# A change to a kernel

A Trainium2 kernel in Tile for eight cores. Each change is traced through the code before it is run; then its result is given, and at the end why.

## The inputs

From the reference program:

~~~python
D_MODEL = 2048
BATCH = 1
SEQ = 256
DEPTH = 2
GRID_W = 64
CTX_LEN = 256
N_BRANCH = 4
BRANCH_W = 512
HEAD_DIM = 64
NA_HEADS = BRANCH_W // HEAD_DIM
NA_WIN_ROWS = 8
NA_WIN_COLS = 16
POOL_SIZES = (2, 4, 8, 16)
POOL_GROUP = BRANCH_W // len(POOL_SIZES)
GQA_Q_HEADS = BRANCH_W // HEAD_DIM
GQA_KV_HEADS = 2
Q_BLOCK = 128
ROPE_THETA = 10000.0
CONV_WIDTH = 31
EPS = 1e-6
PROJ_PARTS = (
    ("a_k", BRANCH_W), ("a_v", BRANCH_W),
    ("c_k", GQA_KV_HEADS * HEAD_DIM), ("c_v", GQA_KV_HEADS * HEAD_DIM),
    ("a_q", BRANCH_W), ("c_q", BRANCH_W),
    ("a_gate", BRANCH_W), ("b_in", BRANCH_W), ("b_gate", BRANCH_W),
    ("c_gate", BRANCH_W), ("d_glu", 2 * BRANCH_W), ("d_gate", BRANCH_W),
    ("merge", N_BRANCH * D_MODEL),
)
KV_COLS = 2 * BRANCH_W + 2 * GQA_KV_HEADS * HEAD_DIM
IN_COLS = sum(w for _, w in PROJ_PARTS)
kernel_name = "hybrid_parallel_gated_diffusion_block"
_drawn_inputs = setup_float32
def setup_float32(seed: int = 0) -> dict:
    key = jax.random.key(0)
    ks = jax.random.split(key, 24)
    f = jnp.float32
    nrm = lambda k, shape, s: jax.random.normal(k, shape, f) * s
    return {
        "x": nrm(ks[0], (BATCH, SEQ, D_MODEL), 1.0),
        "c": nrm(ks[1], (BATCH, D_MODEL), 1.0),
        "ctx": nrm(ks[2], (BATCH, CTX_LEN, D_MODEL), 1.0),
        "c_ctx": nrm(ks[3], (D_MODEL,), 1.0),
        "w_ada": nrm(ks[4], (DEPTH, D_MODEL, 3 * D_MODEL), D_MODEL ** -0.5),
        "b_ada": nrm(ks[5], (DEPTH, 3 * D_MODEL), 0.01),
        "g_pre": 1.0 + nrm(ks[6], (DEPTH, D_MODEL), 0.05),
        "g_post": 1.0 + nrm(ks[7], (DEPTH, D_MODEL), 0.05),
        "w_in": nrm(ks[8], (DEPTH, D_MODEL, IN_COLS), D_MODEL ** -0.5),
        "na_rpb": nrm(ks[9], (DEPTH, NA_HEADS, 2 * NA_WIN_ROWS - 1, 2 * NA_WIN_COLS - 1), 0.1),
        "pool_w": nrm(ks[10], (DEPTH, len(POOL_SIZES), POOL_GROUP, POOL_GROUP), POOL_GROUP ** -0.5),
        "pool_scale": 1.0 + nrm(ks[11], (DEPTH, BRANCH_W), 0.1),
        "q_norm": 1.0 + nrm(ks[12], (DEPTH, HEAD_DIM), 0.05),
        "k_norm": 1.0 + nrm(ks[13], (DEPTH, HEAD_DIM), 0.05),
        "conv_w": nrm(ks[14], (DEPTH, CONV_WIDTH, BRANCH_W), CONV_WIDTH ** -0.5),
        "conv_b": nrm(ks[15], (DEPTH, BRANCH_W), 0.01),
        "conv_ln_g": 1.0 + nrm(ks[16], (DEPTH, BRANCH_W), 0.05),
        "conv_ln_b": nrm(ks[17], (DEPTH, BRANCH_W), 0.01),
        "conv_pw": nrm(ks[18], (DEPTH, BRANCH_W, BRANCH_W), BRANCH_W ** -0.5),
        "w_branch": nrm(ks[19], (DEPTH, N_BRANCH, BRANCH_W, D_MODEL), BRANCH_W ** -0.5),
        "w_out": nrm(ks[20], (DEPTH, D_MODEL, D_MODEL), D_MODEL ** -0.5),
    }
def setup_float32(seed=0):
    import zlib
    import numpy as np
    out = dict(_drawn_inputs(seed))
    spreads = {}
    factors = {'b_ada': 3.121,
     'na_rpb': 8.0,
     'q_norm': 8.0,
     'k_norm': 8.0,
     'conv_b': 8.0,
     'conv_ln_g': 2.957,
     'conv_ln_b': 8.0}
    for name, (base, spread) in spreads.items():
        noise = np.random.default_rng([zlib.crc32(name.encode()), seed]).standard_normal(out[name].shape)
        drawn = base * np.exp(spread * noise) if base else spread * noise
        out[name] = __import__('jax').numpy.asarray(drawn.astype(out[name].dtype))
    for name, factor in factors.items():
        out[name] = (out[name] * factor).astype(out[name].dtype)
    return out
def setup_inputs():
    return {k: jnp.asarray(v).astype(jnp.bfloat16) for k, v in setup_float32(0).items()}
~~~

## The kernel

This version passes the check below. Parts that the changes do not touch are left out, as marked.

~~~python
import sys
import numpy as np
import ml_dtypes
from concourse import mybir
import concourse.bass as bass
BF = mybir.dt.bfloat16
F32 = mybir.dt.float32
I32 = mybir.dt.int32
AF = mybir.ActivationFunctionType
OP = mybir.AluOpType
AX = mybir.AxisListType
EPS = 1e-6
GRID = 64
def input_shard_spec():
    return {}
def _consts():
    p = np.arange(128)
    cb = np.zeros((128, 384), np.float32)
    cb[:, 0:128] = np.eye(128)
    cb[:, 128:256] = (p[:, None] // 64 == p[None, :] // 64) / 512.0
    cb[:, 256:384] = np.eye(128) + np.roll(np.eye(128), 64, axis=1)
    cf = np.zeros((128, 512), np.float32)
# ... lines 23 to 26 left out
    C = np.zeros((256, 64), np.float32)
    S = np.zeros((256, 64), np.float32)
# ... lines 29 to 51 left out
def kernel(tc, ins, outs):
    nc = tc.nc
    V, A, G, T = nc.vector, nc.scalar, nc.gpsimd, nc.tensor
# ... lines 55 to 68 left out
    GRP = [list(range(8))]
# ... lines 70 to 73 left out
    ade = nc.dram_tensor("ade", [8, 2048], F32)
    brow = nc.dram_tensor("brow", [2, 7, 64 * 127], BF)
    from contextlib import ExitStack
    with ExitStack() as st:
        P1 = st.enter_context(tc.sbuf_pool(name="p1", bufs=1))
        PB = st.enter_context(tc.sbuf_pool(name="pb", bufs=3))
        P2 = st.enter_context(tc.sbuf_pool(name="p2", bufs=2))
        PJ = st.enter_context(tc.psum_pool(name="pj", bufs=2))
        SY = st.enter_context(tc.psum_pool(name="sy", bufs=2))
        TP = st.enter_context(tc.psum_pool(name="tp", bufs=1))
        MS = st.enter_context(tc.psum_pool(name="ms", bufs=1))
        MG = st.enter_context(tc.psum_pool(name="mg", bufs=2))
        def ps(pool, shape, dt=F32):
            fr = sys._getframe(1)
            nm = fr.f_code.co_name + "".join(str(fr.f_locals.get(k, "")) for k in ("l", "s", "which"))
            return pool.tile(shape, dt, name="ps_" + nm, tag="t_" + pool.name)
        def ld(dst, src, eng=None):
            return (eng or sy).dma_start(out=dst, in_=src)
        def mm(o, l, r, first, last):
            T.matmul(o, lhsT=l, rhs=r, start=first, stop=last)
        identf = P1.tile([128, 128], F32, name="identf")
        cbt = P1.tile([128, 384], BF, name="cbt_s")
        ld(cbt[:], cb_d[:, :], nc.scalar)
        cft = P1.tile([128, 512], F32, name="cft_s")
        ident = cbt[:, 0:128]
        blkln = cbt[:, 128:256]
        rt = []
        for l in range(2):
            r = P1.tile([128, 128], BF, name=f"rt{l}")
            G.memset(r[:], 0.0)
            rt.append(r)
        wfill = P1.tile([128, 512], BF, name="wfill", tag="jk")
        V.memset(wfill[:], 0.0)
        rc = P1.tile([128, 128], BF, name="rc")
        G.memset(rc[:], 0.0)
        rc2 = P1.tile([128, 128], BF, name="rc2")
        nh_ = P1.tile([128, 4], F32, name="nh")
# ... lines 111 to 114 left out
        ld(rc[16:32, :], c_ctx[:].rearrange("(k p) -> k p", p=128), ae)
        def ldrow(r, nm, l, of, eng=None):
            off = o256 if eng is None else a256
            ld(rc[r:r + 2, :] if r < 40 else rc2[r:r + 2, :],
               ins[nm][l, ds(off + of, 256)].rearrange("(k p) -> k p", p=128), eng)
# ... lines 120 to 123 left out
        xts = [P1.tile([128, 2, 2048], BF, name=f"xt{s}", tag=("wb", "GA")[s]) for s in range(2)]
        xt = lambda i: xts[i // 2][:, i % 2, :]
        w_ada = ins["w_ada"]
        st.enter_context(tc.manual_schedule(engines={mybir.EngineType.SP}))
        man = st.enter_context(ExitStack())
        man.enter_context(tc.manual_schedule(engines={mybir.EngineType.SP, mybir.EngineType.PE}))
        def load_ada(l, of, nm, tag, nk=4):
            wa = P1.tile([128, 16, 256], BF, name=nm, tag=tag)
            for k0 in range(0, 16, nk):
                ld(wa[:, k0:k0 + nk, :],
                   w_ada[l, k0 * 128:(k0 + nk) * 128, ds(o256 + of, 256)].rearrange("(k p) c -> p k c", p=128))
            return wa
# ... lines 136 to 140 left out
        def wslice(l, off, n):
            return w_in[l, :, ds(off, n)].rearrange("(k p) c -> p k c", p=128)
        GSPEC = {
# ... lines 144 to 153 left out
        def loadw(l, g, gate=None):
            n, parts = GSPEC[g]
            w = P1.tile([128, 16, n], BF, name=f"w_{g}{l}", tag=f"w_{g}")
            if gate is not None:
                V.tensor_copy(w[0:1, 0, 0:1], gate)
            for c0, off, wd in parts:
                nk = {64: 8, 128: 8, 256: 4}[wd]
                for k0 in range(0, 16, nk):
                    ld(w[:, k0:k0 + nk, c0:c0 + wd],
                       w_in[l, k0 * 128:(k0 + nk) * 128, ds(off(), wd)].rearrange("(k p) c -> p k c", p=128))
            return w
        W = {}
# ... lines 166 to 168 left out
        L = [dict(), dict()]
        def load_small(l):
            d = L[l]
            two = lambda a, n: a.unsqueeze(1).broadcast_to([n, 2, 64])
            row = lambda a, b: rt[l][a:b, :].rearrange("r (h p) -> r h p", h=2)
            ld(row(48, 63), ins["conv_w"][l, 0:30, ds(o64, 64)].rearrange("(j s) c -> j s c", s=2))
            ld(rt[l][63:64, 0:64], ins["conv_w"][l, 30:31, ds(o64, 64)])
            ld(row(64, 72), two(ins["conv_ln_g"][l, :].rearrange("(r p) -> r p", p=64), 8))
            ld(row(72, 80), two(ins["conv_ln_b"][l, :].rearrange("(r p) -> r p", p=64), 8))
            ld(row(80, 81), two(ins["conv_b"][l:l + 1, ds(o64, 64)], 1))
            ld(row(81, 82), two(ins["pool_scale"][l:l + 1, ds(o64, 64)], 1))
        def load_small2(l):
            d = L[l]
            d["pw"] = pw = P1.tile([128, 8, 64], BF, name=f"pw{l}", tag="pw")
            d["plw"] = plw = P1.tile([128, 128], BF, name=f"plw{l}", tag="plw")
            d["gn"] = gn = P1.tile([128, 2, 64], BF, name=f"gn{l}", tag="gn")
            ld(gn[:, 0, :], ins["k_norm"][l:l + 1, :].broadcast_to([128, 64]))
            ld(gn[:, 1, :], ins["q_norm"][l:l + 1, :].broadcast_to([128, 64]))
            ld(plw[:].rearrange("p (h c) -> p h c", h=2),
               ins["pool_w"][l].rearrange("g k c -> (g k) c")[ds(ogr, 128), ds(ohalf, 64)].unsqueeze(1).broadcast_to([128, 2, 64]))
            for hh in range(2):
                ld(pw[hh * 64:hh * 64 + 64, :, :], ins["conv_pw"][l, :, ds(o64, 64)].rearrange("(r p) c -> p r c", p=64))
        def load_rpb(l, step, eng):
            d = L[l]
            if step == 0:
                d["lr"] = lr = P1.tile([64, 7, 127], BF, name=f"lr{l}", tag="lsq")
# ... lines 195 to 198 left out
            else:
                d["bt"] = bt = P1.tile([128, 8, 64], BF, name=f"bt{l}", tag="bt")
# ... lines 201 to 203 left out
        def prep_small(l, need_c):
            d = L[l]
            tp = ps(TP, [128, 128], BF)
            T.transpose(tp[:], rt[l][:], ident)
            ct = P1.tile([128, 128], F32, name=f"ct{l}")
            d["ct"] = ct
            V.tensor_copy(ct[:, 48:96], tp[:, 48:96])
            D2 = P1.tile([128, 16, 128], BF, name=f"D2{l}", tag="D2")
            for eng, a, b in ((V, 0, 10), (G, 10, 16)):
                eng.tensor_tensor(out=D2[:, a:b], in0=cbt[:, 256:384].unsqueeze(1).broadcast_to([128, b - a, 128]),
                                  in1=ct[:, 48 + a:48 + b].unsqueeze(2).broadcast_to([128, b - a, 128]), op=OP.mult)
            d["D2"] = D2
        def prep_small2(l):
            d = L[l]
            bias = P1.tile([128, 2, 4, 64], BF, name=f"bias{l}", tag="bias")
            for qt in range(2):
                V.tensor_tensor(out=bias[:, qt], in0=d["bt"][:, 3 - 2 * qt:7 - 2 * qt, :],
                                in1=cft[:, 384:448].unsqueeze(1).broadcast_to([128, 4, 64]), op=OP.add)
            d["bias"] = bias
            gn = P1.tile([128, 2, 64], F32, name=f"gnf{l}", tag="gnf")
            V.tensor_copy(gn[:, 0, :], d["gn"][:, 0, :])
            V.tensor_scalar(out=gn[:, 1, :], in0=d["gn"][:, 1, :], scalar1=0.125, scalar2=None, op0=OP.mult)
            Cg = P1.tile([128, 2, 2, 64], F32, name=f"Cg{l}", tag="Cg")
            Sg = P1.tile([128, 2, 2, 64], F32, name=f"Sg{l}", tag="Sg")
            V.tensor_tensor(out=Cg[:], in0=cft[:, 128:256].rearrange("p (t d) -> p t d", t=2).unsqueeze(2).broadcast_to([128, 2, 2, 64]),
                            in1=gn[:].unsqueeze(1).broadcast_to([128, 2, 2, 64]), op=OP.mult)
            gr = gn[:].rearrange("p k (a h i) -> p (k a) h i", a=2, h=2)
            sc = cft[:, 256:384].rearrange("p (t a h i) -> p t a h i", t=2, a=2, h=2)
            for tt in range(2):
                for k in range(2):
                    for h in range(2):
                        V.tensor_tensor(
                            out=Sg[:, tt, k, :].rearrange("p (a h i) -> p a h i", a=2, h=2)[:, :, h, :],
                            in0=sc[:, tt, :, h, :],
                            in1=gn[:, k, :].rearrange("p (a h i) -> p a h i", a=2, h=2)[:, :, 1 - h, :], op=OP.mult)
            d.update(gnf=gn, Cg=Cg, Sg=Sg)
        def loadb(l):
            wb = P1.tile([128, 2, 8, 256], BF, name=f"wb{l}", tag="wb")
            for pr, lo, hi in ((0, 0, 1), (1, 3, 2)):
                for hh, br in ((0, lo), (1, hi)):
                    for r0 in (0, 4):
                        ld(wb[hh * 64:hh * 64 + 64, pr, r0:r0 + 4],
                           ins["w_branch"][l, br, r0 * 64:r0 * 64 + 256, ds(o256, 256)].rearrange("(r p) c -> p r c", p=64))
            return wb
        def loado(l):
            wo = P1.tile([128, 2, 2048], BF, name=f"wo{l}", tag="wo")
            for k in range(2):
                for q in range(4):
                    ld(wo[:, k, q * 512:(q + 1) * 512], ins["w_out"][l, ds(o256 + 128 * k, 128), q * 512:(q + 1) * 512])
            return wo
        AB = P1.tile([128, 8, 8], F32, name="AB")
        CV = {}
        for key in ((0, 0), (0, 1)):
            CV[key] = P1.tile([128, 8, 128], BF, name="cv%d%d" % key, tag="cv%d" % key[1])
        big = lambda nm: PB.tile([128, 8, 512], BF, name=nm, tag="big")
        OG, ZA, HX = {}, {}, {}
        OG[0, 0], OG[0, 1], ZA[0, 0] = big("og00"), big("og01"), big("za00")
        tp = ps(TP, [128, 128], BF)
        T.transpose(tp[:], rc[:], ident)
        c0 = P1.tile([128, 40], F32, name="c0")
        V.tensor_copy(c0[:], tp[:, 0:40])
        th0 = P1.tile([128, 32], F32, name="th0")
# ... lines 266 to 268 left out
        scv = P1.tile([128, 16, 4], BF, name="scv")
        thk = th0[:].rearrange("p (v k) -> p k v", v=2)
        V.tensor_copy(scv[:, :, 0:2], thk)
        V.tensor_tensor(out=scv[:, :, 2:4], in0=thk, in1=scv[:, :, 0:2], op=OP.subtract)
        V.tensor_scalar(out=c0[:, 36:38], in0=c0[:, 36:38], scalar1=1.0, scalar2=None, op0=OP.add)
        xT = [P1.tile([128, 16, 256], BF, name=f"xT{s}", tag=f"xT{s}") for s in range(2)]
        rs = P1.tile([128, 4], F32, name="rs0")
        def prenorm(i):
            ss = P1.tile([128, 1], F32, name=f"ss{i}")
            junk = P1.tile([128, 2048], BF, name="junk", tag="mg%d" % (i % 2))
            if i % 2 == 0:
                A.activation(out=junk[:], in_=xt(i), func=AF.Square, accum_out=ss[:])
            else:
                V.scalar_tensor_tensor(out=junk[:], in0=xt(i), scalar=1.0, in1=xt(i),
                                       op0=OP.mult, op1=OP.mult, accum_out=ss[:])
            V.tensor_scalar(out=ss[:], in0=ss[:], scalar1=1.0 / 2048, scalar2=EPS, op0=OP.mult, op1=OP.add)
            G.tensor_tensor(out=rs[:, i:i + 1], in0=ss[:], in1=nhalf, op=OP.pow)
            V.tensor_scalar(out=xt(i), in0=xt(i), scalar1=rs[:, i:i + 1], scalar2=None, op0=OP.mult)
            for h in range(2):
                tq = ps(PJ, [128, 8, 128], BF)
                for j in range(8):
                    T.transpose(tq[:, j, :], xt(i)[:, (h * 8 + j) * 128:(h * 8 + j + 1) * 128], ident)
                o = xT[i // 2][:, h * 8:(h + 1) * 8, (i % 2) * 128:(i % 2) * 128 + 128]
                if h == 0:
                    V.tensor_copy(o, tq[:])
                else:
                    A.copy(o, tq[:])
        def adamm_mm(pa, was, j0, j1):
            for j in range(j0, j1):
                for kt in range(16):
                    mm(pa[:, j, :], was[j // 2][:, kt, (j % 2) * 128:(j % 2) * 128 + 128], scv[:, kt, :], kt == 0, kt == 15)
        def warm(n):
            p = ps(SY, [128, 512])
            for _ in range(n):
                mm(p[:], ident, wfill[:], True, True)
        def adamm_ev(pa, n):
            r = P1.tile([128, n, 2, 2], F32, name=f"ar{n}", tag="ar")
            V.tensor_copy(r[:], pa[:].rearrange("p j (a v) -> p j a v", a=2))
            V.tensor_tensor(out=r[:, :, 0], in0=r[:, :, 0], in1=r[:, :, 1], op=OP.add)
            return r
        def adamm(was, n):
            pa = ps(MG, [128, n, 4])
            adamm_mm(pa, was, 0, n)
            return adamm_ev(pa, n)
        pa_ps = ps(MG, [128, 4, 4])
        adamm_mm(pa_ps, wa0, 0, 2)
        prenorm(0)
# ... lines 316 to 318 left out
        abl = P1.tile([128, 2, 2, 2], F32, name="abl")
        for t in range(2):
            V.tensor_scalar(out=abl[:, t, 0, :], in0=pa[:, 2 + t, 0, :], scalar1=c0[:, 36 + t:37 + t],
                            scalar2=c0[:, 32 + t:33 + t], op0=OP.add, op1=OP.mult)
            V.tensor_scalar(out=abl[:, t, 1, :], in0=pa[:, t, 0, :], scalar1=c0[:, 34 + t:35 + t],
                            scalar2=None, op0=OP.add)
        col = st.enter_context(ExitStack())
        ccx = {}
        nsem = [0]
        def open_col(shared):
            col.close()
            ccx["cc"] = col.enter_context(tc.collective(replica_groups=GRP, shared_outs=shared, sems=len(shared) + 4))
            nsem[0] = 0
        open_col([AB[:], ade[:, :], CV[0, 0][:], CV[0, 1][:], OG[0, 0][:], OG[0, 1][:], ZA[0, 0][:]])
        def xchg(dst, src, pat, a2a=False):
            cc = ccx["cc"]
            s_ = cc.sems[nsem[0]]
            nsem[0] += 1
            kw = dict(rearrange=pat) if a2a else dict(repeat=pat)
            inc = cc.remote_dma_broadcast_einops(dst, src, remote_sem=s_, **kw)
            cc.wait_inc(s_, inc, acquire=[dst])
        xchg(AB[:], abl[:].rearrange("p a b c -> p (a b c)"), "R p f -> S p R f")
# ... lines 341 to 344 left out
        load_rpb(0, 0, sy)
        W[0, "qk"] = loadw(0, "qk")
        load_small(0)
        W[0, "tm"] = loadw(0, "tm")
# ... lines 349 to 353 left out
        PM = P1.tile([128, 2, 256], BF, name="PM")
        ld(PM[:], pm_d[:, :].rearrange("(g t) s -> g t s", t=256)[ds(pid // 2, 1)].rearrange("g (t p) s -> p (g t) s", p=128))
        G.memset(rc2[:], 0.0)
        for k, (l, of) in enumerate(ada2):
# ... lines 358 to 360 left out
        def modulate(s):
            lastv = lasta = lastg = None
            for kt in range(16):
                r, t = kt // 2, kt % 2
# ... lines 365 to 369 left out
                elif kt % 4 == 3:
                    lasta = A.activation(out=o, in_=o, func=AF.Identity, scale=a_, bias=b_)
                else:
                    lastv = V.tensor_scalar(out=o, in0=o, scalar1=a_, scalar2=b_, op0=OP.mult, op1=OP.add)
            return lastv, lasta, lastg
        def rhsT(l, s):
            if l == 0:
                return lambda kt: xT[s][:, kt, :]
            h = HX[s][:].rearrange("p S (k t) -> p S k t", k=16)
            return lambda kt: h[:, :, kt, :]
        def lhsTok(l, s):
            if l == 0:
                return lambda kt, tt: xT[s][:, kt, tt * 128:tt * 128 + 128]
            hc = st_(l, s).get("hc") or copy_hc(s)[0]
            return lambda kt, tt: hc[:, kt, tt * 128:tt * 128 + 128]
        def copy_hc(s):
            hc = P1.tile([128, 16, 256], BF, name=f"hc{s}", tag="wa")
            src = lambda tt: HX[s][:, tt * 4:tt * 4 + 4, :].rearrange("p S (k t) -> p S k t", k=16)
            dst = lambda tt: hc[:, :, tt * 128:tt * 128 + 128].rearrange("p k (S t) -> p S k t", S=4)
            a = V.tensor_copy(dst(0), src(0))
            b = A.copy(dst(1), src(1))
            st_(1, s)["hc"] = hc
            return hc, a, b
        def projT(l, s, o, w, c0_):
            f = rhsT(l, s)
            oo = o if l == 0 else o.rearrange("p (a b) -> p a b", b=32)
            for kt in range(16):
                last = T.matmul(oo, lhsT=w[:, kt, c0_:c0_ + 128], rhs=f(kt), start=kt == 0, stop=kt == 15)
            return last
        S = {}
        def st_(l, s):
            return S.setdefault((l, s), {})
        def layer_tiles(l):
            d = L[l]
            d["KT"] = P1.tile([128, 512], BF, name=f"KT{l}", tag="KT")
            G.memset(d["KT"][64:128, :], 0.0)
            d["KC"] = P1.tile([128, 512], BF, name=f"KC{l}", tag="KC")
            d["VU"] = P1.tile([128, 4, 256], BF, name=f"VU{l}", tag="VU")
            for s in range(2 if l == 0 else 1):
                aq = P1.tile([128, 256], BF, name=f"aq{l}{s}", tag=f"aq{s}")
                cq = P1.tile([128, 2, 256], BF, name=f"cq{l}{s}", tag=f"cq{s}")
                G.memset(aq[64:128, :], 0.0)
                U = P1.tile([128, 288], BF, name=f"U{l}{s}", tag=f"U{s}")
                G.memset(U[:], 0.0)
                st_(l, s).update(aq=aq, cq=cq, U=U)
        def do_glu(l, s, part=None):
            if part in (None, 0):
                st_(l, s)["glup"] = ps(PJ, [128, 256])
                last = projT(l, s, st_(l, s)["glup"][:], W[l, "glu"], 0)
            if part == 0:
                return last
            p = st_(l, s)["glup"]
            U = st_(l, s)["U"]
            th = P1.tile([64, 256], F32, name="gth", tag="sq")
            A.activation(out=th[:], in_=p[64:128, :], func=AF.Tanh, scale=0.5)
            V.scalar_tensor_tensor(out=U[0:64, 15:271], in0=th[:], scalar=1.0, in1=p[0:64, :],
                                   op0=OP.add, op1=OP.mult)
            V.tensor_copy(U[64:128, 14:270], U[0:64, 15:271])
        def do_qk(l, s, kv_only=False):
            p = ps(PJ, [128, 256])
            projT(l, s, p[:], W[l, "qk"], 0)
            if not kv_only:
                V.tensor_scalar(out=st_(l, s)["aq"][0:64, :], in0=p[0:64, :], scalar1=0.125, scalar2=None, op0=OP.mult)
            V.tensor_copy(L[l]["KT"][0:64, s * 256:(s + 1) * 256], p[64:128, :])
        def do_tm(l, s, kv_only=False):
            d = L[l]
            f = lhsTok(l, s)
            n = 256 if kv_only else 384
            qk = P1.tile([128, 2, 128], F32, name="qk", tag="qk")
            for tt in range(2):
                p = ps(PJ, [128, 384])
                for kt in range(16):
                    last = T.matmul(p[:, 0:n], lhsT=f(kt, tt), rhs=W[l, "tm"][:, kt, 0:n], start=kt == 0, stop=kt == 15)
                A.copy(qk[:, tt, :], p[:, 0:128])
                A.copy(d["VU"][:, s * 2 + tt, 0:n - 128], p[:, 128:n])
            sq = P1.tile([128, 4, 64], F32, name="sq", tag="sq")
            q4 = qk[:].rearrange("p t (k d) -> p (t k) d", k=2)
            G.tensor_tensor(out=sq[:], in0=q4, in1=q4, op=OP.mult)
            ms = P2.tile([128, 4], F32, name="qms", tag="qms")
            V.tensor_reduce(out=ms[:], in_=sq[:], axis=AX.X, op=OP.add)
            V.tensor_scalar(out=ms[:], in0=ms[:], scalar1=1.0 / 64, scalar2=EPS, op0=OP.mult, op1=OP.add)
            rr = P2.tile([128, 4], F32, name="qrr", tag="qrr")
            G.tensor_tensor(out=rr[:], in0=ms[:], in1=nh_[:], op=OP.pow)
            r1 = P1.tile([128, 4, 64], F32, name="r1", tag="r1")
            if s == 0:
                V.tensor_tensor(out=r1[:], in0=q4, in1=d["Cg"][:].rearrange("p t k d -> p (t k) d"), op=OP.mult)
                r2 = P1.tile([128, 4, 64], F32, name="r2", tag="r2")
                v8 = lambda a: a.rearrange("p t (a h i) -> p (t a) h i", a=2, h=2)
                for h in range(2):
                    V.tensor_tensor(out=v8(r2[:])[:, :, h, :], in0=v8(q4)[:, :, 1 - h, :],
                                    in1=v8(d["Sg"][:].rearrange("p t k d -> p (t k) d"))[:, :, h, :], op=OP.mult)
                V.tensor_tensor(out=r1[:], in0=r1[:], in1=r2[:], op=OP.add)
            else:
                V.tensor_tensor(out=r1[:].rearrange("p (t k) d -> p t k d", t=2),
                                in0=q4.rearrange("p (t k) d -> p t k d", t=2),
                                in1=d["gnf"][:].unsqueeze(1).broadcast_to([128, 2, 2, 64]), op=OP.mult)
            V.tensor_tensor(out=r1[:], in0=r1[:], in1=rr[:].unsqueeze(2).broadcast_to([128, 4, 64]), op=OP.mult)
            r1v = r1[:].rearrange("p (t k) d -> p t k d", t=2)
            q6 = P2.tile([128, 2, 6, 64], BF, name="q6", tag="q6")
            qb = r1v[:, :, 1:2, :].broadcast_to([128, 2, 2, 64])
            A.copy(q6[:, :, 0, :], r1v[:, :, 0, :])
            G.tensor_tensor(out=q6[:, :, 1, :], in0=r1v[:, :, 0, :], in1=q6[:, :, 0, :], op=OP.subtract)
            if not kv_only:
                V.tensor_copy(q6[:, :, 2:4, :], qb)
                V.tensor_tensor(out=q6[:, :, 4:6, :], in0=qb, in1=q6[:, :, 2:4, :], op=OP.subtract)
            tq = ps(TP, [128, 3, 256], BF)
            ne = 1 if kv_only else 3
            for e_ in range(ne):
                for tt in range(2):
                    T.transpose(tq[:, e_, tt * 128:(tt + 1) * 128], q6[:, tt, 2 * e_:2 * e_ + 2, :].rearrange("p k d -> p (k d)"), ident)
            V.tensor_copy(d["KC"][:, s * 256:(s + 1) * 256], tq[:, 0, :])
            if not kv_only:
                A.copy(st_(l, s)["cq"][:], tq[:, 1:3, :])
            return last
        def do_gates(l, s):
            p = ps(PJ, [128, 2, 256])
            for i in range(2):
                projT(l, s, p[:, i, :], W[l, "g"], i * 128)
            th = P1.tile([128, 2, 256], BF, name="sgt", tag="r2")
            A.activation(out=th[:], in_=p[:], func=AF.Tanh, scale=0.5)
            sg = P1.tile([128, 2, 256], BF, name=f"sg{l}{s}", tag=f"sg{s}")
            V.scalar_tensor_tensor(out=sg[:], in0=th[:], scalar=1.0, in1=p[:], op0=OP.add, op1=OP.mult)
            st_(l, s)["sg"] = sg
            st_(l, s)["og"] = P1.tile([128, 2, 256], BF, name=f"ogl{l}{s}", tag=f"ogl{s}")
        def do_conv(l, s):
            d, e = L[l], st_(l, s)
            p = ps(SY, [128, 256])
            for j in range(16):
                mm(p[:], d["D2"][:, j, :], e["U"][:, 2 * j:2 * j + 256], j == 0, j == 15)
            yl = P1.tile([128, 128], BF, name="yl", tag="yl")
            for h in range(2):
                hs = slice(h * 64, h * 64 + 64)
                V.tensor_scalar(out=yl[hs, :], in0=p[hs, h * 128:(h + 1) * 128], scalar1=0.5,
                                scalar2=d["ct"][hs, 80:81], op0=OP.mult, op1=OP.add)
            xchg(CV[l, s][:], yl[:], "R p f -> S p R f")
        def do_ln(l, s, split=False):
            d, e, cv = L[l], st_(l, s), CV[l, s]
            sq = P1.tile([128, 8, 128], BF, name="lsq", tag="lsq")
            V.tensor_tensor(out=sq[:], in0=cv[:], in1=cv[:], op=OP.mult)
            p = ps(MS, [128, 2, 128])
            for i, src in enumerate((cv, sq)):
                for r in range(8):
                    mm(p[:, i, :], blkln, src[:, r, :], r == 0, r == 7)
            m2 = P1.tile([128, 128], F32, name="m2", tag="m2")
            A.activation(out=m2[:], in_=p[:, 0, :], func=AF.Square)
            mu = P1.tile([128, 128], BF, name="mu", tag="mu")
            V.tensor_copy(mu[:], p[:, 0, :])
            bc = lambda a: a[:].unsqueeze(1).broadcast_to([128, 8, 128])
            w = P1.tile([128, 8, 128], BF, name="lw", tag="lw")
            G.tensor_tensor(out=w[:], in0=cv[:], in1=bc(mu), op=OP.subtract)
            v = P1.tile([128, 128], F32, name="lv", tag="lv")
            V.scalar_tensor_tensor(out=v[:], in0=p[:, 1, :], scalar=EPS, in1=m2[:], op0=OP.add, op1=OP.subtract)
            V.tensor_scalar(out=v[:], in0=v[:], scalar1=EPS, scalar2=None, op0=OP.max)
            y = P1.tile([128, 128], F32, name="ly", tag="ly")
            V.tensor_scalar(out=m2[:].bitcast(I32), in0=v[:].bitcast(I32), scalar1=1, scalar2=None,
                            op0=OP.logical_shift_right)
            V.tensor_scalar(out=y[:].bitcast(I32), in0=m2[:].bitcast(I32), scalar1=-1.0, scalar2=float(0x5f3759df),
                            op0=OP.mult, op1=OP.add)
            V.tensor_scalar(out=v[:], in0=v[:], scalar1=-0.5, scalar2=None, op0=OP.mult)
            yb = P1.tile([128, 128], BF, name="yb", tag="yb")
            for it in range(2):
                V.tensor_tensor(out=m2[:], in0=y[:], in1=y[:], op=OP.mult)
                V.tensor_tensor(out=m2[:], in0=m2[:], in1=v[:], op=OP.mult)
                V.scalar_tensor_tensor(out=(y if it == 0 else yb)[:], in0=m2[:], scalar=1.5, in1=y[:], op0=OP.add, op1=OP.mult)
            t = sq
            for hf in range(2):
                rs_ = slice(hf * 4, hf * 4 + 4)
                V.tensor_tensor(out=w[:, rs_], in0=w[:, rs_], in1=yb[:].unsqueeze(1).broadcast_to([128, 4, 128]), op=OP.mult)
                for r in range(hf * 4, hf * 4 + 4):
                    V.tensor_scalar(out=w[:, r, :], in0=w[:, r, :], scalar1=d["ct"][:, 64 + r:65 + r],
                                    scalar2=d["ct"][:, 72 + r:73 + r], op0=OP.mult, op1=OP.add)
                A.activation(out=t[:, rs_], in_=w[:, rs_], func=AF.Tanh, scale=0.5)
            for hf in range(2):
                rs_ = slice(hf * 4, hf * 4 + 4)
                V.scalar_tensor_tensor(out=w[:, rs_], in0=t[:, rs_], scalar=1.0, in1=w[:, rs_], op0=OP.add, op1=OP.mult)
            def pw():
                for h in range(2):
                    hs = slice(h * 64, h * 64 + 64)
                    pd = ps(SY, [128, 128])
                    for r in range(8):
                        mm(pd[0:64, :], d["pw"][hs, r, :], w[hs, r, :], r == 0, r == 7)
                    cs = slice(h * 128, h * 128 + 128)
                    V.scalar_tensor_tensor(out=e["og"][0:64, 1, cs], in0=pd[0:64, :], scalar=0.5,
                                           in1=e["sg"][0:64, 1, cs], op0=OP.mult, op1=OP.mult)
            if split:
                return pw
            pw()
        def do_pool(l, s):
            d, e = L[l], st_(l, s)
            p = ps(MS, [128, 256])
            for tt in range(2):
                mm(p[:], d["VU"][:, s * 2 + tt, 128:256], PM[:, tt, :], tt == 0, tt == 1)
            dT = P1.tile([128, 256], BF, name="dT", tag="dT")
            A.copy(dT[:], p[:])
            p2 = ps(MS, [128, 256])
            mm(p2[:], d["plw"][:], dT[:], True, True)
            V.scalar_tensor_tensor(out=e["og"][64:128, 0, :], in0=p2[64:128, :], scalar=d["ct"][64:128, 81:82],
                                   in1=e["sg"][64:128, 0, :], op0=OP.mult, op1=OP.mult)
        def do_attn(l, s, which):
            d, e = L[l], st_(l, s)
            q = e["aq"] if which == "a" else e["cq"]
            nk, k0 = (4, 0) if s == 0 else (2, 2)
            bias = d["bias"] if (which == "a" and s == 0) else None
            pt = P1.tile([128, 4, 256], BF, name="pt", tag="pt")
            for qt in range(2):
                qs = slice(qt * 128, qt * 128 + 128)
                sc = ps(SY, [128, 512])
                n = nk * 128
                if which == "a":
                    mm(sc[:, 0:n], q[:, qs], d["KT"][:, k0 * 128:k0 * 128 + n], True, bias is None)
                else:
                    for e_ in range(2):
                        mm(sc[:, 0:n], q[:, e_, qs], d["KC"][:, k0 * 128:k0 * 128 + n], e_ == 0, e_ == 1)
                if bias is not None:
                    mm(sc[:, 0:256], ident, bias[:, qt].rearrange("p j k -> p (j k)"), False, True)
                mx = P2.tile([128, 2], F32, name="mx", tag="mx")
                V.tensor_reduce(out=mx[:, 0:1], in_=sc[:, 0:n], axis=AX.X, op=OP.max, negate=True)
                pe = P2.tile([128, 512], BF, name="pe", tag="pe")
                A.activation(out=pe[:, 0:n], in_=sc[:, 0:n], func=AF.Exp, bias=mx[:, 0:1], accum_out=mx[:, 1:2])
                V.reciprocal(mx[:, 1:2], mx[:, 1:2])
                V.tensor_scalar(out=pe[:, 0:n], in0=pe[:, 0:n], scalar1=mx[:, 1:2], scalar2=None, op0=OP.mult)
                tq = ps(TP, [128, 4, 128], BF)
                for k in range(nk):
                    T.transpose(tq[:, k, :], pe[:, k * 128:(k + 1) * 128], ident)
                A.copy(pt[:, 0:nk, qs], tq[:, 0:nk, :])
            o = ps(MS, [128, 256])
            for k in range(nk):
                mm(o[:], d["VU"][:, k0 + k, 0:128], pt[:, k, :], k == 0, k == nk - 1)
            hs, i = (slice(0, 64), 0) if which == "a" else (slice(64, 128), 1)
            V.tensor_tensor(out=e["og"][hs, i, :], in0=o[hs, :], in1=e["sg"][hs, i, :], op=OP.mult)
        def send_og(l, s, i):
            xchg(OG[l, s][:, :, i * 256:(i + 1) * 256], st_(l, s)["og"][:, i, :], "R p f -> S p R f")
        def do_merge(l, s, bs=(0, 1, 3, 2)):
            if "mg" not in st_(l, s):
                st_(l, s)["mg"] = P1.tile([128, 4, 512], BF, name=f"mg{l}{s}", tag=f"mg{s}")
            mg = st_(l, s)["mg"]
            for b in bs:
                merge_mm(l, s, b, 0)
                merge_mm(l, s, b, 1)
        def merge_mm(l, s, b, mt):
            e = st_(l, s)
            if mt == 0:
                e["mgp"] = ps(MG, [128, 2, 256])
            projT(l, s, e["mgp"][:, mt, :], W[l, f"m{b}"], mt * 128)
            if mt == 1:
                A.activation(out=e["mg"][:, b, :], in_=e["mgp"][:].rearrange("p m t -> p (m t)"), func=AF.Tanh, scale=0.5)
        def do_branch(l, s, mid=None):
            mg, og, wb = st_(l, s)["mg"], OG[l, s], W[l, "b"]
            def half(pp, hh, pr, mts):
                hs = slice(hh * 64, hh * 64 + 64)
                for i, mt in enumerate(mts):
                    o = pp[:, i * 256:(i + 1) * 256]
                    yield [lambda r=r, o=o, mt=mt: mm(o, wb[hs, pr, r, mt * 128:(mt + 1) * 128],
                                                      og[hs, r, pr * 256:(pr + 1) * 256], r == 0, r == 7) for r in range(8)]
            def pair(pool, pr, mts):
                pp = [ps(pool, [128, 256 * len(mts)]) for _ in range(2)]
                for a, b in zip(half(pp[0], 0, pr, mts), half(pp[1], 1, pr, mts)):
                    for fa, fb in zip(a, b):
                        fa()
                        fb()
                return pp
            def gated(p, b, c0_, n, tag, nm):
                t = P1.tile([128, n], BF, name=nm, tag=tag)
                V.scalar_tensor_tensor(out=t[:], in0=mg[:, b, c0_:c0_ + n], scalar=1.0, in1=p[:], op0=OP.add, op1=OP.mult)
                return t
            p0 = pair(PJ, 0, (0, 1))
            if mid:
                mid()
            p1 = pair(MG, 1, (0,))
            acc = gated(p0[0], 0, 0, 512, "ya", "ya")
            t = gated(p0[1], 1, 0, 512, "yb0", "yb0")
            V.tensor_tensor(out=acc[:], in0=acc[:], in1=t[:], op=OP.add)
            yf = P1.tile([128, 2, 2, 128], BF, name="yf", tag="yf")
            pv = lambda a: a.rearrange("p (S t q) -> p S t q", S=8, t=2)
            for mt in range(2):
                if mt == 1:
                    p1 = pair(PJ, 1, (1,))
                ta = gated(p1[0], 3, mt * 256, 256, "yc0", "yc0")
                tb = gated(p1[1], 2, mt * 256, 256, "yc1", "yc1")
                V.tensor_tensor(out=ta[:], in0=ta[:], in1=acc[:, mt * 256:(mt + 1) * 256], op=OP.add)
                V.tensor_tensor(out=yf[:, mt].rearrange("p t (S q) -> p S t q", S=8), in0=pv(ta[:]), in1=pv(tb[:]), op=OP.add)
            return yf
        def do_out(l, s, acc):
            wo = W[l, "o"]
            zs = P1.tile([128, 4, 2, 512], BF, name="zs", tag="wa")
            tiles = {}
            def omm(cc_, tt, ko):
                if ko == 0:
                    tiles[cc_, tt] = ps((MG, PJ)[cc_ % 2], [128, 512])
                mm(tiles[cc_, tt][:], acc[:, ko, tt, :], wo[:, ko, cc_ * 512:(cc_ + 1) * 512], ko == 0, ko == 1)
            for cc_ in range(4):
                if cc_ == 0:
                    for ko in range(2):
                        for tt in range(2):
                            omm(cc_, tt, ko)
                for tt in range(2):
                    if cc_ > 0:
                        omm(cc_, tt, 0)
                        omm(cc_, tt, 1)
                    p = tiles[cc_, tt]
                    if tt == 0:
                        V.tensor_copy(zs[:, cc_, tt, :], p[:])
                    else:
                        A.copy(zs[:, cc_, tt, :], p[:])
                if cc_ % 2 == 1:
                    xchg(ZA[l, s][cc_ * 32 - 32:cc_ * 32 + 32], zs[:, cc_ - 1:cc_ + 1].rearrange("p c t f -> p (c t) f"),
                         "R (S p) q f -> S (q p) R f", a2a=True)
            return zs
        def rstd_of(src, scale, tag):
            jk = P1.tile([128, 512], BF, name="jk", tag="jk")
            s1 = P2.tile([128, 3], F32, name="s1", tag="s1")
            A.activation(out=jk[:], in_=src, func=AF.Square, accum_out=s1[:, 0:1])
            p = ps(MS, [128, 1])
            mm(p[:], blk32, s1[:, 0:1], True, True)
            V.tensor_scalar(out=s1[:, 1:2], in0=p[:], scalar1=scale, scalar2=EPS, op0=OP.mult, op1=OP.add)
            G.tensor_tensor(out=s1[:, 2:3], in0=s1[:, 1:2], in1=nhalf, op=OP.pow)
            return s1[:, 2:3]
        XN = {}
        post_mm = [None]
        def do_post(l, s):
            za = ZA[l, s]
            p = ps(PJ, [128, 512])
            for r in range(8):
                post_mm[0] = T.matmul(p[:], lhsT=ident, rhs=za[:, r, :], start=r == 0, stop=r == 7)
            r1 = rstd_of(p[:], 1.0 / (16 * 2048), "a")
            gi = s * 4 + (0 if l == 0 else 3)
            t = P1.tile([128, 512], F32, name="pt1", tag="lw")
            V.scalar_tensor_tensor(out=t[:], in0=p[:], scalar=r1, in1=GA[:, gi, :], op0=OP.mult, op1=OP.mult)
            if l == 1:
                fo = P1.tile([128, 512], BF, name="fo", tag="hb")
                V.tensor_tensor(out=fo[:], in0=t[:], in1=XN[0][:], op=OP.add)
                return fo
            xn = P1.tile([128, 512], F32, name=f"xn{s}", tag=("xn0", "lsq")[s])
            V.tensor_tensor(out=xn[:], in0=t[:], in1=xres[s][:], op=OP.add)
            XN[s] = xn
            r2 = rstd_of(xn[:], 1.0 / 2048, "b")
            V.scalar_tensor_tensor(out=t[:], in0=xn[:], scalar=r2, in1=GA[:, s * 4 + 2, :], op0=OP.mult, op1=OP.mult)
            hb = P1.tile([128, 512], BF, name="hb", tag="hb")
            V.tensor_tensor(out=hb[:], in0=t[:], in1=GA[:, s * 4 + 1, :], op=OP.add)
            tq = ps(TP, [128, 4, 128], BF)
            for j in range(4):
                T.transpose(tq[:, j, :], hb[:, j * 128:(j + 1) * 128], ident)
            hl = P1.tile([128, 512], BF, name="hl", tag="jk")
            V.tensor_copy(hl[:].rearrange("p (c j t) -> p c j t", c=4, j=4),
                          tq[:].rearrange("p j (c t) -> p c j t", c=4))
            xchg(HX[s][:], hl[:], "R p f -> S p R f")
            return hl
        after = lambda *a: [stk.enter_context(tc.issue_after(q.ins)) for q in a]
        layer_tiles(0)
        lasts = modulate(0)
        warm(4)
        glm = do_glu(0, 0, 0)
        with ExitStack() as stk:
            after(*lasts)
            do_glu(0, 0, 1)
            do_qk(0, 0)
            prenorm(2)
            prenorm(3)
            modulate(1)
            do_glu(0, 1)
        was = [load_ada(*ada2[k], f"wa1{k}", ("wa", "wo", "GA", "wb")[k]) for k in range(4)]
        for b in (0, 1, 3, 2):
            W[0, f"m{b}"] = loadw(0, f"m{b}")
        xres = [P1.tile([128, 512], BF, name=f"xres{s}") for s in range(2)]
        for s, src in ((0, x), (1, ctx)):
            for cc_ in range(4):
                ld(xres[s][cc_ * 32:cc_ * 32 + 32, :], src[0, ds(o32, 32), cc_ * 512:(cc_ + 1) * 512])
        man.close()
        with ExitStack() as stk:
            after(glm, *lasts)
            prep_small(0, True)
            for s in range(2):
                do_conv(0, s)
        do_qk(0, 1)
        prep_small2(0)
        for s in range(2):
            do_tm(0, s)
        c2 = P1.tile([128, 24], F32, name="c2")
        tp = ps(TP, [128, 128], BF)
        T.transpose(tp[:], rc2[:], ident)
        V.tensor_copy(c2[:, 0:16], tp[:, 40:56])
        V.tensor_scalar(out=c2[:, 4:6], in0=c2[:, 4:6], scalar1=1.0, scalar2=None, op0=OP.add)
        V.memset(c2[:, 10:12], 1.0)
        for k in (8, 14):
            V.tensor_scalar(out=c2[:, k:k + 2], in0=c2[:, k:k + 2], scalar1=0.25, scalar2=None, op0=OP.mult)
        do_gates(0, 0)
        do_pool(0, 0)
        do_attn(0, 0, "a")
        send_og(0, 0, 0)
        do_gates(0, 1)
        a2 = P1.tile([128, 2, 8], F32, name="a2")
        def ada_half(hf, was):
            r = adamm(was, 4)
            for h in range(2):
                o = a2[:, h, :].rearrange("p (v k) -> p k v", v=2)[:, 2 * hf:2 * hf + 2, :]
                rv = r[:].rearrange("p (k h) a v -> p h k a v", h=2)[:, h, :, 0, :]
                cc_ = lambda b: c2[:, b + 4 * hf:b + 4 * hf + 4].rearrange("p (k h) -> p h k", h=2)[:, h, :].unsqueeze(2).broadcast_to([128, 2, 2])
                V.tensor_tensor(out=o, in0=rv, in1=cc_(0), op=OP.add)
                V.tensor_tensor(out=o, in0=o, in1=cc_(8), op=OP.mult)
        ada_half(0, was[0:2])
        ada_half(1, was[2:4])
        tq = ps(MG, [8, 2, 128])
        for h in range(2):
            T.transpose(tq[:, h, :], a2[:, h, :], identf[:])
        rowb = P1.tile([8, 256], F32, name="rowb", tag="qk")
        V.tensor_copy(rowb[:], tq[:].rearrange("q h p -> q (h p)"))
        xchg(ade[:, :], rowb[:], "R q f -> S q (R f)")
        do_attn(0, 0, "c")
        do_ln(0, 0)
        send_og(0, 0, 1)
        W[0, "b"] = loadb(0)
        W[0, "o"] = loado(0)
        GA = P1.tile([128, 7, 512], F32, name="GA", tag="GA")
        for h in ((0, 4), (4, 7)):
            for cc_ in range(4):
                ld(GA[cc_ * 32:cc_ * 32 + 32, h[0]:h[1], :],
                   ade[h[0]:h[1], cc_ * 512:(cc_ + 1) * 512].unsqueeze(0).broadcast_to([32, h[1] - h[0], 512]))
        for g in ("glu", "qk"):
            W[1, g] = loadw(1, g)
        do_pool(0, 1)
        do_attn(0, 1, "a")
        send_og(0, 1, 0)
        do_attn(0, 1, "c")
        ln01 = do_ln(0, 1, split=True)
        do_merge(0, 0, (0, 1))
        do_merge(0, 0, (3, 2))
        def ln01_send():
            ln01()
            send_og(0, 1, 1)
        W[1, "tm"] = loadw(1, "tm")
        acc = do_branch(0, 0, ln01_send)
        zs = do_out(0, 0, acc)
        W[1, "g"] = loadw(1, "g", zs[0:1, 3, 1, 0:1])
        load_small(1)
        load_small2(1)
        for q in range(3):
            load_rpb(1, q, sy)
        HX[0] = P1.tile([128, 8, 512], BF, name="hx0", tag="xT0")
        ZA[0, 1] = big("za01")
        CV[1, 0] = P1.tile([128, 8, 128], BF, name="cv10", tag="cv0")
        open_col([HX[0][:], ZA[0, 1][:], CV[1, 0][:]])
        do_merge(0, 1, (0,))
        merge_mm(0, 1, 1, 0)
        hl0 = do_post(0, 0)
        with tc.issue_after(post_mm[0].ins):
            merge_mm(0, 1, 1, 1)
            do_merge(0, 1, (3, 2))
        for b in (0, 1, 3, 2):
            W[1, f"m{b}"] = loadw(1, f"m{b}", hl0[0:1, 0:1] if b == 0 else None)
        acc = do_branch(0, 1)
        W[1, "b"] = loadb(1)
        do_out(0, 1, acc)
        W[1, "o"] = loado(1)
        HX[1] = P1.tile([128, 8, 512], BF, name="hx1", tag="xT1")
        OG[1, 0], ZA[1, 0] = big("og10"), big("za10")
        layer_tiles(1)
        do_glu(1, 0)
        prep_small(1, False)
        do_conv(1, 0)
        open_col([HX[1][:], OG[1, 0][:], ZA[1, 0][:]])
        do_post(0, 1)
        do_qk(1, 0)
        prep_small2(1)
        do_gates(1, 0)
        do_tm(1, 0)
        _, h1, h2 = copy_hc(1)
        with ExitStack() as stk:
            after(h1, h2)
            do_ln(1, 0)
            do_pool(1, 0)
        do_merge(1, 0, (0, 1))
        kv_mm = do_tm(1, 1, kv_only=True)
        do_qk(1, 1, kv_only=True)
        do_attn(1, 0, "a")
        send_og(1, 0, 0)
        do_attn(1, 0, "c")
        send_og(1, 0, 1)
        with tc.issue_after(kv_mm.ins):
            do_merge(1, 0, (3, 2))
        acc = do_branch(1, 0)
        do_out(1, 0, acc)
        FIN = big("fin")
        open_col([FIN[:]])
        fo = do_post(1, 0)
        for hf in range(2):
            hs = slice(hf * 256, hf * 256 + 256)
            xchg(FIN[:, :, hs], fo[:, hs], "R p f -> S p R f")
        for hf in range(2):
            for cc_ in range(4):
                ld(out[0].rearrange("(S t) (c f) -> c t S f", t=32, c=4)[cc_][:, :, hf * 256:hf * 256 + 256],
                   FIN[cc_ * 32:cc_ * 32 + 32, :, hf * 256:hf * 256 + 256], (nc.sync, nc.scalar)[cc_ % 2])
        col.close()
~~~

## The check

Each version is built for the chip and then run in the instruction-level simulator with its race detector on. The run must end, and the outputs must be finite and agree with the reference within bounds. A version can fail by a data race, a semaphore race, a deadlock, NaN or inf, wrong values, a read of memory that it has not written, or a refusal by the build. The simulator fills memory that was never written with NaN and refuses most reads of bytes that still belong to an earlier tile. Tile gives a tile its slot at its first write; tiles of one tag take their slots in the order in which the code first writes them, while other ready work may be reordered; a deadlock over slots is found when the kernel is built.

## Change 1, to the kernel above

~~~diff
--- before.py
+++ after.py
@@ -427,16 +427,26 @@
             V.tensor_copy(U[64:128, 14:270], U[0:64, 15:271])
         def do_qk(l, s, kv_only=False):
             p = ps(PJ, [128, 256])
-            projT(l, s, p[:], W[l, "qk"], 0)
+            last = projT(l, s, p[:], W[l, "qk"], 0)
             if not kv_only:
                 V.tensor_scalar(out=st_(l, s)["aq"][0:64, :], in0=p[0:64, :], scalar1=0.125, scalar2=None, op0=OP.mult)
             V.tensor_copy(L[l]["KT"][0:64, s * 256:(s + 1) * 256], p[64:128, :])
+            return last
         def do_tm(l, s, kv_only=False):
+            g = tm_gen(l, s, kv_only)
+            while True:
+                try:
+                    next(g)
+                except StopIteration as e:
+                    return e.value
+        def tm_gen(l, s, kv_only=False):
             d = L[l]
             f = lhsTok(l, s)
             n = 256 if kv_only else 384
             qk = P1.tile([128, 2, 128], F32, name="qk", tag="qk")
             for tt in range(2):
+                if tt == 1:
+                    yield
                 p = ps(PJ, [128, 384])
                 for kt in range(16):
                     last = T.matmul(p[:, 0:n], lhsT=f(kt, tt), rhs=W[l, "tm"][:, kt, 0:n], start=kt == 0, stop=kt == 15)
@@ -472,6 +482,7 @@
             if not kv_only:
                 V.tensor_copy(q6[:, :, 2:4, :], qb)
                 V.tensor_tensor(out=q6[:, :, 4:6, :], in0=qb, in1=q6[:, :, 2:4, :], op=OP.subtract)
+            yield
             tq = ps(TP, [128, 3, 256], BF)
             ne = 1 if kv_only else 3
             for e_ in range(ne):
@@ -481,10 +492,14 @@
             if not kv_only:
                 A.copy(st_(l, s)["cq"][:], tq[:, 1:3, :])
             return last
-        def do_gates(l, s):
-            p = ps(PJ, [128, 2, 256])
-            for i in range(2):
-                projT(l, s, p[:, i, :], W[l, "g"], i * 128)
+        def do_gates(l, s, part=None):
+            if part in (None, 0):
+                p = st_(l, s)["gp"] = ps(PJ, [128, 2, 256])
+                projT(l, s, p[:, 0, :], W[l, "g"], 0)
+            if part == 0:
+                return
+            p = st_(l, s)["gp"]
+            projT(l, s, p[:, 1, :], W[l, "g"], 128)
             th = P1.tile([128, 2, 256], BF, name="sgt", tag="r2")
             A.activation(out=th[:], in_=p[:], func=AF.Tanh, scale=0.5)
             sg = P1.tile([128, 2, 256], BF, name=f"sg{l}{s}", tag=f"sg{s}")
@@ -687,10 +702,18 @@
         XN = {}
         post_mm = [None]
         def do_post(l, s):
+            g = post_gen(l, s)
+            while True:
+                try:
+                    next(g)
+                except StopIteration as e:
+                    return e.value
+        def post_gen(l, s):
             za = ZA[l, s]
             p = ps(PJ, [128, 512])
             for r in range(8):
                 post_mm[0] = T.matmul(p[:], lhsT=ident, rhs=za[:, r, :], start=r == 0, stop=r == 7)
+            yield
             r1 = rstd_of(p[:], 1.0 / (16 * 2048), "a")
             gi = s * 4 + (0 if l == 0 else 3)
             t = P1.tile([128, 512], F32, name="pt1", tag="lw")
@@ -702,10 +725,12 @@
             xn = P1.tile([128, 512], F32, name=f"xn{s}", tag=("xn0", "lsq")[s])
             V.tensor_tensor(out=xn[:], in0=t[:], in1=xres[s][:], op=OP.add)
             XN[s] = xn
+            yield
             r2 = rstd_of(xn[:], 1.0 / 2048, "b")
             V.scalar_tensor_tensor(out=t[:], in0=xn[:], scalar=r2, in1=GA[:, s * 4 + 2, :], op0=OP.mult, op1=OP.mult)
             hb = P1.tile([128, 512], BF, name="hb", tag="hb")
             V.tensor_tensor(out=hb[:], in0=t[:], in1=GA[:, s * 4 + 1, :], op=OP.add)
+            yield
             tq = ps(TP, [128, 4, 128], BF)
             for j in range(4):
                 T.transpose(tq[:, j, :], hb[:, j * 128:(j + 1) * 128], ident)
@@ -774,9 +799,11 @@
         rowb = P1.tile([8, 256], F32, name="rowb", tag="qk")
         V.tensor_copy(rowb[:], tq[:].rearrange("q h p -> q (h p)"))
         xchg(ade[:, :], rowb[:], "R q f -> S q (R f)")
+        ln00 = do_ln(0, 0, split=True)
         do_attn(0, 0, "c")
-        do_ln(0, 0)
+        ln00()
         send_og(0, 0, 1)
+        ln01 = do_ln(0, 1, split=True)
         W[0, "b"] = loadb(0)
         W[0, "o"] = loado(0)
         GA = P1.tile([128, 7, 512], F32, name="GA", tag="GA")
@@ -790,14 +817,12 @@
         do_attn(0, 1, "a")
         send_og(0, 1, 0)
         do_attn(0, 1, "c")
-        ln01 = do_ln(0, 1, split=True)
+        ln01()
+        send_og(0, 1, 1)
         do_merge(0, 0, (0, 1))
         do_merge(0, 0, (3, 2))
-        def ln01_send():
-            ln01()
-            send_og(0, 1, 1)
         W[1, "tm"] = loadw(1, "tm")
-        acc = do_branch(0, 0, ln01_send)
+        acc = do_branch(0, 0)
         zs = do_out(0, 0, acc)
         W[1, "g"] = loadw(1, "g", zs[0:1, 3, 1, 0:1])
         load_small(1)
@@ -823,23 +848,39 @@
         HX[1] = P1.tile([128, 8, 512], BF, name="hx1", tag="xT1")
         OG[1, 0], ZA[1, 0] = big("og10"), big("za10")
         layer_tiles(1)
-        do_glu(1, 0)
-        prep_small(1, False)
-        do_conv(1, 0)
-        open_col([HX[1][:], OG[1, 0][:], ZA[1, 0][:]])
-        do_post(0, 1)
-        do_qk(1, 0)
-        prep_small2(1)
-        do_gates(1, 0)
-        do_tm(1, 0)
-        _, h1, h2 = copy_hc(1)
-        with ExitStack() as stk:
-            after(h1, h2)
-            do_ln(1, 0)
+        open_l1 = lambda: open_col([HX[1][:], OG[1, 0][:], ZA[1, 0][:]])
+        with tc.manual_schedule(engines={mybir.EngineType.SP, mybir.EngineType.PE}):
+            do_glu(1, 0)
+            prep_small(1, False)
+            do_qk(1, 0)
+            do_conv(1, 0)
+            open_l1()
+            pg = post_gen(1 - 1, 1)
+            next(pg)
+            do_gates(1, 0, 0)
+            next(pg)
+            do_gates(1, 0, 1)
+            next(pg)
+            prep_small2(1)
+            tg = tm_gen(1, 0)
+            next(tg)
+            for _ in pg:
+                pass
+            ln10 = do_ln(1, 0, split=True)
+            next(tg)
+            do_merge(1, 0, (0,))
+            merge_mm(1, 0, 1, 0)
+            for _ in tg:
+                pass
+            merge_mm(1, 0, 1, 1)
             do_pool(1, 0)
-        do_merge(1, 0, (0, 1))
-        kv_mm = do_tm(1, 1, kv_only=True)
-        do_qk(1, 1, kv_only=True)
+            tg = tm_gen(1, 1, True)
+            next(tg)
+            next(tg)
+            kv_mm = do_qk(1, 1, kv_only=True)
+            for _ in tg:
+                pass
+            ln10()
         do_attn(1, 0, "a")
         send_og(1, 0, 0)
         do_attn(1, 0, "c")
@@ -850,6 +891,7 @@
         do_out(1, 0, acc)
         FIN = big("fin")
         open_col([FIN[:]])
+        warm(10)
         fo = do_post(1, 0)
         for hf in range(2):
             hs = slice(hf * 256, hf * 256 + 256)
~~~

### Trace

1. The hunks, in order.
 - `do_qk` now returns its last matmul. It uses PJ and KT as before.
 - `do_tm` drives the new `tm_gen`, with yields before tt == 1 and before the TP transposes. It touches PJ, TP, `qk`, `sq`, `r1`, `r2`, `q6`, KC, VU, cq.
 - `do_gates` splits in two through `st_(l, s)["gp"]`, one PJ tile of [128, 2, 256].
 - `do_post` drives `post_gen`, with yields after the eight matmuls, after `xn`, and after `hb`. It touches PJ, MS, TP, `jk`, `lw`, `lsq`/`xn0`, `hb`.
 - Layer 0: `ln00` is newly split, and it and `ln01` are moved earlier. They touch `lsq`, `lw`, MS, SY. `do_branch(0, 0)` loses its `mid`.
 - Layer 1: a block with SP and PE in manual order interleaves glu, qk, conv, post, gates, tm, ln, merge, pool.
 - The end: `warm(10)` before `do_post(1, 0)`. It touches an SY bank, `ident` and `wfill` (tag `jk`).

2. Generators: do plain `do_tm` and `do_post` still emit everything? The loop calls `next(g)` until `StopIteration` and returns `e.value`. `post_gen` returns `fo` or `hl` and `tm_gen` returns `last`. For l == 1 the `post_gen` return comes after one yield. The emitted order in the undivided calls is unchanged.

3. `do_gates` parts. Part None allocates, projects half 0, then rereads "gp" and projects half 1. Part 0 returns after half 0, and part 1 skips the allocation and reads the stored tile. The two halves are separate start/stop groups in one 2 KiB bank, columns 0-255 and then 256-511. The first group ends before the second starts, so the second `start=True` clears bits only and the finished data of half 0 stays, as the Trainium skill's PSUM page states (`first_mm` clears bits, not data). Between the halves the interposed matmul is `rstd_of`'s, in MS. No harm.

4. PJ has two slots. In the manual block the first tiles are glu (slot 0) and qk (slot 1), then `post_gen`'s p once glu's is read out, then gates once qk's is read out. Both p and the gates tile are live together. The next PJ tile is tm's tt = 0, which needs p released. p's last reader is the `scalar_tensor_tensor` writing `t`, emitted in the second `next(pg)`, before `tg` starts. It depends on the MS matmul, which precedes it on PE. The tt = 1 tile needs the gates slot, freed after `sg`, also already emitted. No PE instruction waits on a later PE instruction here.

5. Layer 0, tag `lw`: `ln00`'s w is last read by the closure `ln00()`, which runs before `ln01 = do_ln(0, 1, split=True)` writes its w. `ln01()` then runs before `do_post(0, 0)` takes `pt1` under `lw`. Tag `lsq`: the orders are `lr0` from `load_rpb(0, 0)`, ln00's sq, ln01's sq, `lr1` from `load_rpb(1, 0)`, `xn1`, ln10's sq. Each predecessor's readers are emitted earlier in the program. `ln01()` reads `e["sg"]` for s = 1, written by `do_gates(0, 1)` earlier, and CV[0, 1] comes from `do_conv(0, 1)`. `send_og(0, 1, 1)` follows both writers of that half: rows 64-127 from attn "c" and rows 0-63 from pw. It is still in the first collective, whose sems are 7 + 4 = 11. Its xchgs are AB, two conv, ade and four og, eight in all among the printed lines, so the move adds none.

6. Layer 1, tag `wa`: `copy_hc(0)` inside the first `next(tg)` follows do_out(0, 1)'s zs. `copy_hc(1)` follows tm(1, 0)'s two matmul groups, both emitted before it. It reads HX[1], whose sender `hl` is emitted by `for _ in pg` earlier, with its four transposes ahead on PE. The removed `after(h1, h2)` set scheduling edges only, and the data edges on hc remain. `rhsT(1, 1)` in `do_qk(1, 1)` reads HX[1] directly, after the same `wait_inc`.

7. Layer 1, `lw` and others: `pt1` (t) is last read by `hb`, emitted in the third `next(pg)`. ln10's w comes after and is held until `ln10()`, with no other `lw` writer in between (`fo`'s `pt1` comes much later). `r2`: the gates' `sgt` is read by sg before tm's `r2` is written. MG: merge b = 0 takes one tile and b = 1 another, and `do_merge(1, 0, (3, 2))` comes after the block. TP is used serially: rt, hl's tq, tm(1, 0), tm(1, 1). Collective sems in the second group: HX0, two ZA chunks, conv, that is 4 of 7; conv stays before `open_l1()`.

8. The new `warm(10)`. Its lines are `p = ps(SY, [128, 512])` and `mm(p[:], ident, wfill[:], True, True)`. Who owns wfill's bytes then? `wfill = P1.tile([128, 512], BF, name="wfill", tag="jk")`, with P1 at `bufs=1`, so tag `jk` has one slot. It is written once, by `V.memset(wfill[:], 0.0)`, at the start. The same tag is taken by `jk = P1.tile(... tag="jk")` in `rstd_of` and by `hl = P1.tile(... name="hl", tag="jk")`. Before the change the printed reads of wfill were `warm(4)` after `modulate(0)`, before any `rstd_of`. Lines 316 to 318 are left out, but they also stand early.

9. Follow the slot. A tile gives its slot up only when all of its accessors are done. With the change, wfill's accessors include the ten matmuls issued after the last `open_col`. The next tile of tag `jk` is the `jk` of `do_post(0, 0)`, first written by `A.activation(out=jk[:], in_=src, func=AF.Square, ...)`. It must therefore wait until `warm(10)` has read wfill.

10. Can `warm(10)` run early and break that wait? PE outside the manual block can be reordered, so this has to be asked. Its target is an SY tile with two slots, and tiles of one tag are first written in code order. So warm's tile comes after the SY tiles of `do_conv(1, 0)`, of `ln10()` and of `do_attn(1, 0, ...)`. `do_conv(1, 0)` reads U, written from `do_glu(1, 0)`, which reads HX[0]. HX[0] arrives by `xchg(HX[s][:], hl[:], ...)` in `do_post(0, 0)`, and hl needs `hb`, which needs r2 and r1 from `rstd_of`, whose first instruction writes `jk`. hl is itself a later `jk` tile.

11. The cycle: jk of `do_post(0, 0)` waits for wfill's release; the release waits for `warm(10)`; warm's SY tile waits behind `do_conv(1, 0)`'s; that waits for HX[0]; HX[0] waits for hl; hl waits for that jk. No printed line gives wfill a fresh tile or a second memset, so nothing opens the ring. Would the late read instead see another tile's bytes? Only if the slot were handed on while an accessor is outstanding, which slot release does not allow.

12. Weighing: the reordered layers and split generators close in steps 2 to 7. The cycle of steps 9 to 11 is independent of schedule and is met during the build, before any value is computed. A stale read of wfill is the only rival and ranks well below it. The forecast is a deadlock over the single `jk` slot.

Verdict before the run: it deadlocks (chance of passing: 4 in 100).

### Result

The version deadlocked.

~~~text
concourse.bass_interp.DeadlockException: Deadlock detected!
Tile jk_1753 (needed by I-1755, InstActivation from kernel.py::696) is waiting for a slot of tag 'jk' (without tag= or offset=, a tile's tag is its name) of pool 'p1' (bufs=1); all of that tag's slots are held by wfill_130.
If the tiles on a line above must be live at the same time, raise bufs= for their tag or give some of them another tag.
Core 0, ins I-1757, InstMatmult from kernel.py::93 deadlocked waiting for instruction I-1755, InstActivation from kernel.py::696 to complete in instruction I-1757
Core 0, ins I-1758, InstTensorScalarPtr from kernel.py::699 deadlocked waiting for instruction I-1757, InstMatmult from kernel.py::93 to complete in instruction I-1758
Core 0, ins I-1759, InstTensorTensor from kernel.py::700 deadlocked waiting for instruction I-1758, InstTensorScalarPtr from kernel.py::699 to complete in instruction I-1759
Core 0, ins I-1761, InstTensorScalarPtr from kernel.py::720 deadlocked waiting for instruction I-1755, InstActivation from kernel.py::696 to complete in instruction I-1761
Core 0, ins I-1761, InstTensorScalarPtr from kernel.py::720 deadlocked waiting for instruction I-1759, InstTensorTensor from kernel.py::700 to complete in instruction I-1761
Core 0, ins I-1763, InstTensorTensor from kernel.py::726 deadlocked waiting for instruction I-1761, InstTensorScalarPtr from kernel.py::720 to complete in instruction I-1763
Core 0, ins I-1766, InstActivation from kernel.py::696 deadlocked waiting for instruction I-1763, InstTensorTensor from kernel.py::726 to complete in instruction I-1766
Core 0, ins I-1766, InstActivation from kernel.py::696 deadlocked waiting for instruction I-1755, InstActivation from kernel.py::696 to start in instruction I-1766
Core 0, ins I-1768, InstMatmult from kernel.py::93 deadlocked waiting for instruction I-1766, InstActivation from kernel.py::696 to complete in instruction I-1768
Core 0, ins I-1768, InstMatmult from kernels/tile_ow
~~~

## Trying a fix

Steps 8 to 11 found it: jk_1753, needed by I-1755, is the first `jk` tile of `do_post(0, 0)`, and wfill_130 holds the only slot for `warm(10)`. I-1757 to I-1768 follow behind; the message is cut there. `warm(10)` needs a newly zeroed tile.

~~~diff
--- before.py
+++ after.py
@@ -892,4 +892,6 @@
         FIN = big("fin")
         open_col([FIN[:]])
+        wfill = P1.tile([128, 512], BF, name="wfill1", tag="jk")
+        V.memset(wfill[:], 0.0)
         warm(10)
         fo = do_post(1, 0)
~~~

The first wfill is released after its early readers, so `do_post(0, 0)` gets the slot. `warm` reads the rebound name, whose tile follows the `hl` of `do_post(0, 1)` and precedes the `jk` of `do_post(1, 0)`. Tag `jk` keeps its size, so no SBUF is added. The SY order stays as it was. The remaining risk is a second fault in the manual PE order of layer 1, which this deadlock would have hidden; steps 4 to 7 found none. Chance of passing: 82 in 100.

The patched version passed the check.

The pass confirms that a newly zeroed `jk` tile for `warm(10)` cures the deadlock, with every hunk of the change kept; the patched version was not run on a chip. The memset must wait for the `hl` of `do_post(0, 1)`, and the Square that writes `jk` in `do_post(1, 0)` waits for the ten matmuls. The reordered hunks passed together; none was tested alone. A tag of its own for wfill, as the message proposes, would be another way to free `jk`; it was not tried.

## Why change 1 failed

A slot of a tag stays held until all accessors of its tile are done, and a reader added late in the program counts among them. Here `warm(10)` cannot run first: its SY tile comes after that of `do_conv(1, 0)`, which needs HX[0] and so the `jk` write of `do_post(0, 0)`, and that write waits for wfill's slot. The message shows which tile waits and which one holds the slot; the rest of the ring follows from the code and from how Tile orders and releases tiles. Before the change the printed use of wfill was `warm(4)`, ahead of any `rstd_of`, which freed the slot in time.

On a chip. The build stops while the instructions are being ordered, so no program exists and nothing reaches a chip.

The trace in hindsight. Steps 8 to 11 decided it. Step 5 is false in one count: "eight in all among the printed lines" is wrong. Its own list omits the two `ZA[0, 0]` exchanges of `do_out(0, 0, acc)`, made before the second `open_col`, so AB, two conv, ade, four og and two ZA make ten, still within 11. Step 7's four of 7 holds. Step 8 leaned partly on left-out lines 316 to 318, and step 10 on the order of SY tiles. The patched version's pass supports the closings of steps 2 to 7 for the simulator, since it keeps those hunks.

To carry over. When a late read of an old constant tile is added, look up that tile's tag and bufs, and check whether any tile of the same tag must be written before the new read can run.
